# A change to a kernel

A Trainium2 kernel in raw Bass. Each change is traced through the code before it is run; then its result is given, and at the end why.

## The inputs

From the reference program:

~~~python
D_MODEL = 2048
BATCH = 1
SEQ = 256
DEPTH = 2
N_MEM = 256
EPS = 1e-6
SC_WIDTH = 1024
SC_KERNEL = 3
SSD_HEADS = 32
SSD_HEAD_DIM = 64
SSD_WIDTH = SSD_HEADS * SSD_HEAD_DIM
SSD_STATE = 128
SSD_GROUPS = 4
SSD_CONV = 4
SSD_CHUNK = 128
SSD_CONV_DIM = SSD_WIDTH + 2 * SSD_GROUPS * SSD_STATE
DT_MIN = 0.001
DT_MAX = 0.1
MLA_HEADS = 16
MLA_Q_RANK = 768
MLA_KV_RANK = 512
MLA_NOPE = 128
MLA_ROPE = 64
MLA_V = 128
MLA_WIDTH = MLA_HEADS * MLA_V
ROPE_THETA = 10000.0
Q_BLOCK = 128
MEM_HEADS = 4
MEM_HEAD_DIM = 128
MEM_WIDTH = MEM_HEADS * MEM_HEAD_DIM
EVEN_SPLITS = (SC_WIDTH, SC_WIDTH, SC_WIDTH, SC_WIDTH,
               SSD_WIDTH, SSD_CONV_DIM, SSD_HEADS, MEM_WIDTH, MEM_WIDTH)
EVEN_IN = sum(EVEN_SPLITS)
EVEN_OUT = SC_WIDTH + SSD_WIDTH + MEM_WIDTH
ODD_SPLITS = (MLA_Q_RANK, MLA_KV_RANK, MLA_ROPE, MLA_WIDTH, MEM_WIDTH, MEM_WIDTH)
ODD_IN = sum(ODD_SPLITS)
ODD_OUT = MLA_WIDTH + MEM_WIDTH
DEPTH_2 = 1
CHUNK = 64
N_MIXERS = 4
D_FF = 4 * D_MODEL
LRU_C = 8.0
def setup_inputs(seed=0):
    out = dict(first_inputs(seed))
    for name, value in second_inputs(seed + 1).items():
        if name != "x":
            out[name + "_2"] = value
    return out
def setup_inputs(seed=0):
    import zlib
    import numpy as np
    out = dict(_drawn_inputs(seed))
    spreads = {}
    factors = {'mem_norm_w': 8.0,
     'ssd_conv_b': 4.463,
     'norm1_w': 4.374,
     'mla_q_norm_w': 8.0,
     'mla_kv_norm_w': 6.811,
     'norm2_2': 3.304,
     'final_norm_2': 2.883,
     'ret_gn_gain_2': 5.112}
    for name, (base, spread) in spreads.items():
        noise = np.random.default_rng([zlib.crc32(name.encode()), seed]).standard_normal(out[name].shape)
        drawn = base * np.exp(spread * noise) if base else spread * noise
        out[name] = __import__('jax').numpy.asarray(drawn.astype(out[name].dtype))
    for name, factor in factors.items():
        out[name] = (out[name] * factor).astype(out[name].dtype)
    return out
~~~

## The kernel

This version passes the check below. Parts that the changes do not touch are left out, as marked.

~~~python
from contextlib import ExitStack
import numpy as np
import concourse.bass as bass
from concourse import mybir
P = 128
T = 256
D = 2048
EPS = 1e-6
AHEAD = 2
HALF = 8
F32 = mybir.dt.float32
F32R = mybir.dt.float32r
# ... lines 13 to 17 left out
MEM_SCALE = 128 ** -0.5
# ... lines 19 to 22 left out
PHASES = {
# ... lines 24 to 26 left out
    "ssd": ([16] * 12, 4),
    "out0": ([10] * 8, 4),
    "latent": ([16] * 4, 2),
    "latent_tail": ([16] * 3, 1),
    "memq": ([16] * 4, 2),
    "mla": ([6, 6, 6, 8, 8, 16, 8, 8], 8),
    "out1": ([10] * 8, 4),
    "ret_a": ([16] * 12, 4),
    "ret_out_a": ([16] * 4, 4),
    "ret_b": ([16] * 12, 4),
    "ret_out_b": ([16] * 4, 4),
}
for _b in range(FF_BLOCKS):
    PHASES[f"up{_b}"] = ([16] * 4, 4)
# ... lines 41 to 49 stand in the diff
STEPS = [n for n in ORDER if n not in ("latent_tail", "memq")]
STEPS[STEPS.index("latent"):STEPS.index("latent") + 1] = PARTS
VEC = {}
# ... lines 53 to 60 left out
CONST = {}
_at = 0
for _name, _n in (("ident", 128), ("ones", 128), ("upto", 128), ("after", 128)):
# ... lines 64 to 79 left out
def build(nc, streams, w_dt, vecs, consts, mla_mask, ret_tab, ret_decay, pos, x, mem, out):
    ctx = ExitStack()
    with ctx:
# ... lines 83 to 90 left out
        hs = sb("hs", [P, 16, 2, T], F32R)
# ... lines 92 to 94 left out
        kv = sb("kv", [P, 2048])
# ... lines 96 to 103 left out
        mx = ctx.enter_context(nc.psum_tensor("mx", [P, 6, 512], F32))
# ... lines 105 to 107 left out
        ident, ones, upto, after = (con[:, CONST[n][0]:CONST[n][1]] for n in ("ident", "ones", "upto", "after"))
        keys = kv[:, 0:1024].rearrange("p (n t) -> p n t", n=4)
        values = kv[:, 1024:2048].rearrange("p (m c) -> p m c", m=2)
# ... lines 111 to 123 left out
        outs_per = {f"down{b}": 2 for b in range(FF_BLOCKS)} | {"mem": 6, "ret_a": 10, "ret_b": 10} | {"gate_out": 8, "out0": 4, "out1": 4, "ret_out_a": 4, "ret_out_b": 4, "mla": 8}
        first_panel, first_out = {}, {}
        p0 = o0 = 0
        for name in STEPS:
# ... lines 128 to 130 left out
            o0 += outs_per.get(name, len(sizes)) * n
        def panels(name, i=0):
            return Count(first_panel[name], len(SHAPES[name][0]) if SHAPES[name][1] > 1 else 0, i)
        def outputs(name, i=0):
            return Count(first_out[name], outs_per.get(name, len(SHAPES[name][0])) if SHAPES[name][1] > 1 else 0, i)
# ... lines 136 to 147 left out
        def by_rows(name, j):
            return name.startswith("down") or (name in ("mem", "ret_a", "ret_b") and 4 <= j < 8)
# ... lines 150 to 164 left out
        names = """mem_rows0 mem_rows1 mem_rows2 mem_rows3 x_rows con_loaded vec_loaded wdt_loaded mem_squares mem_var mem_rsqrt mem_diag mem_row
# ... lines 166 to 168 left out
            x_spilled x_loaded acc_ready stat_ready var_ready rsqrt_ready h_hi h_ready conv_begun
# ... lines 170 to 173 left out
            angle_ready sin_ready mask_loaded latent_ready latent_squares latent_sums
            lat_scaled lat_hi lat_ready krope_ready
# ... lines 176 to 180 left out
        S = {n: sem(n) for n in names}
        block = ctx.enter_context(nc.Block())
        total_panels = p0
        def run(engine, name, body, first=0):
# ... lines 185 to 187 left out
                body(first)
            else:
                with engine.Fori(first, last) as i:
# ... lines 191 to 197 stand in the diff
        NEXT = {"out0": ([None], "norm1"), "out1": ([None, "final"], "final_norm1_2"), "ret_out_b": ([None], "norm2_2")}
        SQ = {n: 16 * k for k, n in enumerate(NEXT)}
        rows = gen[:, 0:4096].rearrange("p (r c) -> p r c", r=2)
# ... lines 201 to 213 left out
        rstd = wdt[:].rearrange("p a b -> p (a b)")[:, 0:258]
# ... lines 215 to 234 left out
        cosT, sinT, krA, krB, latr = carve(0, [256, 256, 256, 256, 2560])
        lraw = latr.rearrange("p (a t) -> p a t", a=10)
        lnv, lny, lnt, lrstd = carve(3584, [256] * 4)
        mq_m, mz_m, mt_m, qsq_, p_m, pt_m = carve(GEN, [512, 512, 512, 512, 1024, 1024])
        kvsq = xflat[:, 0:1024].rearrange("p (a t) -> p a t", a=4)
        qsq = [w.rearrange("p (a t) -> p a t", a=2) for w in (qsq_, gen[:, 3584:4096])]
        qn_, kn_, vt_, vrow_, zz_, zt_, qr, qro = carve(1024, [512] * 6 + [256] + [256])
        s_, pt_ = carve(GEN + 2432, [768, 768])
        mask = kv[:, 0:384]
        qn, kn, vtm = ([w[:, 0:256], w[:, 256:512]] for w in (qn_, kn_, vt_))
        ang, kk_, tt_ = lnv, lny, lnt
        pos_i = lrstd.bitcast(I32)
        rq, t12, q_r, k_r, vt_r, sd, dec, cs_r, th_r = carve(0, [512, 512, 512, 512, 512, 384, 384, 512, 512])
        o_r = kv[:, 0:1024].rearrange("p (a t) -> p a t", a=4)
        vrow_r = kv[:, 1024:2048].rearrange("p (k c) -> p k c", k=2)
# ... lines 250 to 252 left out
        up_t = [kv[:, 256 * k:256 * k + 256] for k in range(4)]
        up_v, up_y, up_n, rstd_sq = (kv[:, 256 * k:256 * k + 256] for k in range(4, 8))
# ... lines 255 to 300 left out
        def _(pool):
            pool.nop().then_inc(S["kv_free"], 1)
            def spill(i):
                pool.wait_ge(evacuated, outputs("mem", i)(5, 1 + NB))
                pool.wait_ge(S["keys_ready"], i * 1 + 1)
                pool.dma_start(kv_spill[i], kv[:]).then_inc(S["kv_spilled"], 16)
# ... lines 307 to 314 left out
            pool.dma_start(x_spill, xflat).then_inc(S["x_spilled"], 16)
            pool.wait_ge(S["x_spilled"], 16)
# ... lines 317 to 322 left out
            pool.dma_start(kv[:], kv_spill[0]).then_inc(S["kv_loaded"], 16)
            pool.dma_start(pos_i, pos).then_inc(S["pos_loaded"], 16)
            pool.wait_ge(S["h_ready"], 16)
            pool.dma_start(x_spill, xflat).then_inc(S["x_spilled"], 16)
            pool.wait_ge(S["x_spilled"], 32)
# ... lines 328 to 356 left out
        def _(act):
            A = nc.scalar.activation
            def split(name, i, j, h):
                it = part(name, i, j, h)
                if it:
                    c, p, s, a, b = it
                    act.wait_ge(loaded[c.slot(p, 4)], c.filled(p))
                    if h == 0 or (name in ("out0", "out1") and j % 2 == 0) or (name, j) == ("mla", 6) or (by_rows(name, j) and j != 7):
                        act.wait_ge(half_started, c.half(p - 2, h, 1))
                    w, hi, lo = weights(name, i, j + AHEAD, c, p, s, h, a, b)
                    A(hi, w, ACT.Copy).then_inc(hi_ready, 1)
            def copy_half(name, i, o, weight=1):
                c = outputs(name, i)
                act.wait_ge(output_ready, c(o, 1))
                A(half[:, c.slot(o, NB)], pj[:, c.slot(o, NB), 0:T], ACT.Copy).then_inc(half_copied, weight)
            def rows_out(name, i, r, dst, scale=1.0, sums=None):
                O = outputs(name, i)
                act.wait_ge(output_ready, O(4 + r, 1))
                A(dst, pj[:, O.slot(4 + r, NB)], ACT.Copy, scale=scale, accum_out=sums).then_inc(half_copied, 1)
                act.drain().then_inc(evacuated, 1)
            def rsqrt(k, v, y, weight=1):
                nc.scalar.preload_act_table_set(LOG_EXP)
                act.wait_ge(S["var_ready"], k)
                A(y, v, ACT.Ln)
                act.drain()
                A(y, y, ACT.Exp, scale=-0.5).then_inc(S["rsqrt_ready"], weight)
# ... lines 383 to 388 left out
            def row_rsqrt(k, var, rsqrt_):
# ... lines 390 to 392 left out
                A(rs4[:, 2 * k:2 * k + 2], rs4[:, 2 * k:2 * k + 2], ACT.Exp, scale=-0.5).then_inc(S[rsqrt_], 1)
            def hi_columns(g, dst, w):
                act.wait_ge(S["transposed"], g + 1)
                for u in range(2):
                    c = 2 * g + u
                    A(dst[:, c, 0], mx[:, g % 6, T * u:T * (u + 1)], ACT.Copy, scale=V(w, c)).then_inc(S["part_hi"], 1)
# ... lines 399 to 408 left out
            def mem_body(i):
                for j in range(8):
# ... lines 411 to 430 left out
                    for c in H0.get((i, j), ()):
                        act.wait_ge(S["x_normed"], c + 1)
                        A(hs[:, c, 0], x_norm[:, c], ACT.Copy).then_inc(S["x_hi"], 1)
# ... lines 434 to 440 left out
            def gate_body(i):
                for j in range(4):
                    if j == 1:
                        act.wait_ge(evacuated, outputs("gate", i)(0, 1 + NB))
                        A(th_g, z_g, ACT.Tanh, scale=0.5).then_inc(S["gate_tanh"], 1)
# ... lines 446 to 466 left out
            def residual(name, ppo):
                gains, column_gain = NEXT.get(name, ([], None))
                def body(i):
                    for j in range(len(SHAPES[name][0])):
# ... lines 471 to 475 left out
                        if j % ppo == ppo - 1:
# ... lines 477 to 482 left out
                            if column_gain:
                                A(hs[:, i * 4 + o, 0], xT[:, i * 4 + o], ACT.Copy,
                                  scale=dyn(column_gain, i, o)).then_inc(S["h_hi"], 1)
# ... lines 486 to 488 left out
            def mem_exp(c, heads, scores, probs, vh, values_):
                for u in range(heads):
                    A(vh[u].rearrange("p (m c) -> p m c", m=2), values_(u), ACT.Copy)
                    act.wait_ge(S["mem_shift"], c(u, 1))
                    for q in range(2):
                        A(probs[u][:, T * q:T * q + T], scores(u)[:, T * q:T * q + T], ACT.Exp, scale=MEM_SCALE,
                          bias=mstat[:, 4 * u + q:4 * u + q + 1], accum_out=mstat[:, 4 * u + 2 + q:4 * u + 3 + q])
                    act.drain().then_inc(S["mem_probs"], 1)
            def ssd_body(i):
                O = outputs("ssd", i)
                M = Count(0, 1, i)
                for j in range(12):
                    if 2 <= j <= 7:
                        w = VEC["ssd_conv"][0] + 5 * (j - 2)
                        act.wait_ge(evacuated, O(j - 1, 1 + NB))
                        A(th[j % 2], cp[j % 2][:, 0:256], ACT.Identity, scale=vec[:, bass.ds(i * 30 + w, 1)],
# ... lines 505 to 520 left out
                    if j >= 8:
                        act.wait_ge(evacuated, O(j - 1, 1 + NB))
                        A(sz[:, j - 8], cp[j % 2][:, 3:259], ACT.Tanh, scale=0.5).then_inc(S["z_tanh"], 1)
# ... lines 524 to 531 left out
                    split("ssd", i, j, 0)
# ... lines 533 to 535 left out
                    if j == 11:
                        rsqrt(i * 1 + 1, em[0][:, 0:256], em[0][:, 256:512])
                    copy_half("ssd", i, j)
                    if j == 11:
                        nc.scalar.preload_act_table_set(EXP_TANH)
                        act.wait_ge(evacuated, O(11, 1 + NB))
                        A(th0, cv0, ACT.Tanh, scale=0.5).then_inc(S["mz_tanh"], 1)
                    split("ssd", i, j, 1)
# ... lines 544 to 546 left out
            act.wait_ge(S["x_spilled"], 16)
            run(act, "ssd", ssd_body)
            residual("out0", 2)
            def lat_squares(k, dst, c, n):
                act.wait_ge(S["latent_ready"], k)
                A(dst, lraw[:, c:c + n], ACT.Square).then_inc(S["latent_squares"], 1)
            def lat_high(k, c, n):
# ... lines 554 to 585 stand in the diff
                    act.wait_ge(S["mem_pt"], M(u, 1))
                    A(pt_m[:, 512 * u:512 * u + 512], mx[:, 2 + u], ACT.Copy).then_inc(S["mem_pt_copied"], 1)
            def memq_body(i):
                name = f"memq{i}"
                M = Count(4, 2, i)
                for j in range(4):
                    if j == 3:
                        for u in range(2):
                            act.wait_ge(S["mem_shift"], M(u, 1))
                            for q in range(2):
                                A(p_m[:, 512 * u + T * q:512 * u + T * q + T], mx[:, u, T * q:T * q + T], ACT.Exp,
                                  scale=MEM_SCALE, bias=mstat[:, 4 * u + q:4 * u + q + 1],
# ... lines 598 to 624 stand in the diff
                for j in range(8):
                    if opening and j == 3:
                        mem_turned(1)
                    if j == 6:
                        act.wait_ge(S["mla_shift"], i * 1 + 1)
                        for u in range(2):
                            for q, a, b in ((0, 0, 128), (1, 128, 384)):
                                k = 2 * u + q
                                e = s_[:, 384 * u + a:384 * u + b]
                                A(e, e, ACT.Exp, scale=MLA_SCALE, bias=pstat[:, k:k + 1],
                                  accum_out=pstat[:, 4 + k:5 + k])
                        act.drain().then_inc(S["mla_probs"], 1)
                    if j == 3:
                        copy_half("mla", i, 3)
                    split("mla", i, j, 0)
                    if j == 3:
                        copy_half("mla", i, 4)
                    if j < 3:
                        copy_half("mla", i, j)
# ... lines 644 to 647 left out
                    if j == 5:
                        copy_half("mla", i, 6)
                    if j == 7:
# ... lines 651 to 653 left out
                        copy_half("mla", i, 7)
                    split("mla", i, j, 1)
                act.wait_ge(evacuated, O(7, 1 + NB))
                A(zt_, zz_, ACT.Tanh, scale=0.5).then_inc(S["mla_tanh"], 1)
# ... lines 658 to 660 left out
            def ret_body(name, first):
                def body(i, opening=False):
                    O = outputs(name, i)
                    for j in range(12):
                        if j == 9:
# ... lines 666 to 668 left out
                            A(kv[:, 0:1024], o_psum, ACT.Copy).then_inc(S["ret_o"], 1)
                        if j >= 9:
                            n = j - 9
                            act.wait_ge(evacuated, O(j - 3, 1 + NB))
                            A(th_r[:, T * (n % 2):T * (n % 2) + T], sg_r[:, n], ACT.Tanh,
                              scale=0.5).then_inc(S["ret_tanh"], 1)
                        if j == 10:
                            rsqrt(i * 1 + (NORM[name] + 1), vt_r[:, 0:256], vt_r[:, 256:512])
# ... lines 677 to 680 left out
                        if j < 4 or j >= 8:
                            copy_half(name, i, j if j < 4 else j - 2)
                        if j == 7:
                            for r in range(2):
                                rows_out(name, i, r, vrow_r[:, r], rstd[:, 256 + r:257 + r], v_sum[:, r:r + 1])
                        split(name, i, j, 1)
                        if opening and j == 0:
                            rsqrt(NORM["b_ret"] + 1, nv2, ny2, 2)
                    act.wait_ge(evacuated, O(9, 1 + NB))
                    A(th_r[:, T:2 * T], sg_r[:, 3], ACT.Tanh, scale=0.5).then_inc(S["ret_tanh"], 1)
# ... lines 691 to 693 left out
            for ph, first in (("ret_a", 0), ("ret_b", 4)):
# ... lines 695 to 698 left out
            for b in range(FF_BLOCKS):
# ... lines 700 to 709 left out
                def down_body(i):
# ... lines 711 to 719 left out
                    if name == LAST:
                        for r in range(2):
# ... lines 722 to 724 left out
                            if isinstance(i, int):
# ... lines 726 to 730 left out
                                A(fin[:, 4 + r:5 + r], fin[:, 4 + r:5 + r], ACT.Exp,
                                  scale=-0.5).then_inc(S["fin_rsqrt"], 1)
# ... lines 733 to 736 left out
                def fin_scale(r, n):
                    w = rows[:, r, 512 * n:512 * n + 512]
                    A(w, w, ACT.Copy, scale=fin[:, 2 + r:3 + r]).then_inc(S["fin_act"], 1)
# ... lines 740 to 744 left out
        def _(dve):
            v = nc.vector
            TT, TS, STT = v.tensor_tensor, v.tensor_scalar, v.scalar_tensor_tensor
            def split(name, i, j, h):
                it = part(name, i, j, h)
                if it:
                    c, p, s, a, b = it
                    dve.wait_ge(hi_ready, c.half(p, h))
                    w, hi, lo = weights(name, i, j + AHEAD, c, p, s, h, a, b)
                    TT(lo, w, hi.bitcast(F32), ALU.subtract).then_inc(split_ready, 1)
            def evac(name, i, o, dst, weight=1, scale=None, via=None):
                c = outputs(name, i)
                dve.wait_ge(half_copied, c(o, 1))
                k = c.slot(o, NB)
                if scale is None:
                    TT(dst, pj[:, k, T:2 * T], half[:, k], ALU.add).then_inc(evacuated, weight)
                else:
                    via = dst if via is None else via
                    TT(via, pj[:, k, T:2 * T], half[:, k], ALU.add)
                    dve.drain()
                    TT(dst, via, scale, ALU.mult).then_inc(evacuated, weight)
# ... lines 766 to 780 left out
            def variance(k, bank, n, vv, a=0, b=T):
                dve.wait_ge(S["stat_ready"], k)
                TS(vv, mx[:, bank, a:b], 1.0 / n, EPS, ALU.mult, ALU.add).then_inc(S["var_ready"], 1)
# ... lines 784 to 792 left out
            def row_inverse(k, rsqrt):
                dve.wait_ge(S[rsqrt], 1)
# ... lines 795 to 816 left out
            def h0_lo(cs):
                for c in cs:
                    dve.wait_ge(S["x_hi"], c + 1)
                    TT(hs[:, c, 1], x_norm[:, c], hs[:, c, 0].bitcast(F32), ALU.subtract).then_inc(S["h0_ready"], 1)
# ... lines 821 to 931 left out
            def residual(name, ppo, opp=1, x_all=None):
# ... lines 933 to 937 left out
                def body(i):
                    def column(gain, o):
                        return vec[:, bass.ds(i * 4 + (VEC[gain][0] + o), 1)]
                    for j in range(len(SHAPES[name][0])):
# ... lines 942 to 954 left out
                        if j % ppo == ppo - 1 and gains:
# ... lines 956 to 958 left out
                            if column_gain:
                                dve.wait_ge(S["h_hi"], i * 4 + (SQ[name] + o + 1))
                                STT(out=hs[:, i * 4 + o, 1], in0=xT[:, i * 4 + o], scalar=column(column_gain, o),
                                    in1=hs[:, i * 4 + o, 0].bitcast(F32), op0=ALU.mult,
                                    op1=ALU.subtract).then_inc(S["h_ready"], 1)
# ... lines 964 to 1000 left out
            def ssd_body(i):
# ... lines 1002 to 1005 left out
                def conv(n):
                    src, t3, t2 = cp[n % 2], cv[n % 2], th[n % 2]
# ... lines 1008 to 1039 left out
                for j in range(12):
# ... lines 1041 to 1050 left out
                    if j == 5:
                        dve.wait_ge(S["seg_ready"], i * 4 + 3)
                        TT(r0.rearrange("p (h d) -> p h d", h=8),
                           da[:, 1, bass.ds(i * 8, 8)].unsqueeze(2).to_broadcast([P, 8, 64]),
                           ones[:, 0:64].unsqueeze(1).to_broadcast([P, 8, 64]), ALU.mult).then_inc(S["eq_lhs"], 1)
# ... lines 1056 to 1096 left out
                    split("ssd", i, j, 0)
# ... lines 1098 to 1106 left out
                    if j == 11:
                        variance(i * 1 + 1, 5, 512, nrm[0])
                    evac("ssd", i, j, mq_s if j == 0 else cv0 if j == 11 else cp[(j - 1) % 2][:, 3:259])
                    if j < 11:
                        split("ssd", i, j, 1)
# ... lines 1112 to 1122 left out
                split("ssd", i, 11, 1)
# ... lines 1124 to 1127 left out
            dve.wait_ge(S["x_spilled"], 16)
            run(dve, "ssd", ssd_body)
# ... lines 1130 to 1135 left out
            def angles(j):
# ... lines 1137 to 1152 left out
                if j == 3:
                    dve.wait_ge(S["sin_ready"], 1)
                    TT(cosT, cosT, cosT, ALU.mult)
                    TS(sinT, sinT, V("sin_sign"), None, ALU.mult)
# ... lines 1157 to 1180 stand in the diff
                    TT(krB[a:a + 32], krA[b:b + 32], sinT[b:b + 32], ALU.mult)
                dve.drain()
                TT(krA, krA, cosT, ALU.mult)
                dve.drain()
                TT(krA, krA, krB, ALU.add)
                dve.drain()
                v.tensor_copy(krB[64:128], krA[64:128])
# ... lines 1188 to 1207 stand in the diff
            def lat_low(k, c, n):
                for t in range(n):
                    dve.wait_ge(S["lat_hi"], k + t + 1)
                    STT(out=lat[:, c + t, 1], in0=lraw[:, c + t], scalar=V("kv_norm", c + t),
                        in1=lat[:, c + t, 0].bitcast(F32), op0=ALU.mult, op1=ALU.subtract).then_inc(S["lat_ready"], 1)
            def lat_root(k):
                dve.wait_ge(S["rsqrt_ready"], k)
                newton(lnv, lny, lnt, lrstd)
# ... lines 1216 to 1224 left out
                hi_lo((yy[:, :, 0], yy[:, :, 1]), mt_m.rearrange("p (u t) -> p u t", u=2)
                      ).then_inc(S["y_mem"], 2)
            def memq_body(i):
# ... lines 1228 to 1268 stand in the diff
            def mla_gate(i):
                dve.wait_ge(S["mla_tanh"], i * 1)
                STT(out=zz_, in0=zt_, scalar=1.0, in1=zz_, op0=ALU.add, op1=ALU.mult)
# ... lines 1272 to 1276 left out
            def mla_body(i, opening=False):
                for j in range(8):
                    if j == 5:
                        if not opening:
# ... lines 1281 to 1289 left out
                        if opening:
# ... lines 1291 to 1301 left out
                    if j == 3:
                        evac("mla", i, 3, kn[0])
                    split("mla", i, j, 0)
                    if j == 3:
                        evac("mla", i, 4, kn[1])
                        dve.wait_ge(S["rope_turned"], i * 1 + 1)
                        TT(qr, qr, cosT, ALU.mult)
                        dve.drain()
                        TT(qr, qr, qro, ALU.add)
# ... lines 1311 to 1316 stand in the diff
                    split("mla", i, j, 1)
            mla_body(0, True)
            run(dve, "mla", mla_body, 1)
# ... lines 1320 to 1322 left out
            def ret_variance():
                dve.wait_ge(S["stat_ready"], NORM["b_ret"] + 1)
# ... lines 1325 to 1330 left out
            def ret_inverse():
                dve.wait_ge(S["rsqrt_ready"], NORM["b_ret"] + 1)
# ... lines 1333 to 1338 left out
                TT(rstd, ny2[:, 0:258], nt2[:, 0:258], ALU.mult)
# ... lines 1340 to 1342 left out
                for k in range(2):
                    TT(cs_r[:, T * k:T * k + T], cs_r[:, T * k:T * k + T], rstd[:, 0:T], ALU.mult)
            def ret_body(name, first):
                def body(i, opening=False):
# ... lines 1347 to 1350 left out
                    def rotate(src, dst):
                        dve.drain()
                        a, b = src[:, 0:256], src[:, 256:512]
# ... lines 1354 to 1434 left out
            for b in range(FF_BLOCKS):
                def up_body(i, opening=False):
                    for j in range(4):
# ... lines 1438 to 1442 left out
                        if opening and j == 0:
                            dve.wait_ge(S["rsqrt_ready"], NORM["b_mlp"] + 1)
# ... lines 1445 to 1513 left out
        def _(pe):
# ... lines 1515 to 1571 left out
            def whole(name, i, j, src, before={}, mid={}, o=None):
                panel(name, i, j, [(j if o is None else o, tiles(src, 0, 16), 0, True, True, 1)], before, mid)
# ... lines 1574 to 1597 left out
            def spread(ready, bank, done):
                pe.wait_ge(S[ready], 1)
                mm(mx[:, bank, 0:T], ones, diag, start=True, stop=True).then_inc(S[done], 1)
# ... lines 1601 to 1678 left out
            def two_panels(name, src, cut_, wait):
# ... lines 1680 to 1700 left out
            def square_sum(ready, n=1, rows=False, columns=True):
                pe.wait_ge(S["acc_ready"], ready)
                for k in range(n):
                    if rows:
                        for r in range(2):
                            ins = mm(mx[:, k, T + r:T + r + 1], acc[k][:, 128 * r:128 * r + 128], ones[:, 0:1],
                                     start=True, stop=True)
                    if columns:
                        ins = mm(mx[:, k, 0:T], ones, acc[k], start=True, stop=True)
                    ins.then_inc(S["stat_ready"], 1)
# ... lines 1711 to 1725 left out
            def ssd_body(i):
                O = outputs("ssd", i)
# ... lines 1728 to 1741 left out
                def scores():
# ... lines 1743 to 1750 left out
                def stat():
                    pe.wait_ge(S["ssd_summed"], i * 1 + 1)
                    mm(mx[:, 5, 0:T], ones, ssq[:, 0], start=True, stop=True).then_inc(S["stat_ready"], 1)
                for j in range(12):
                    whole("ssd", i, j, hs, mid={4: scores} if j == 2 else {9: yoff} if j == 10 else {15: stat} if j == 11 else {})
# ... lines 1756 to 1790 left out
            run(pe, "ssd", ssd_body)
            pe.wait_ge(S["y_ssd"], 12)
            residual("out0", 2, ys, {3: (S["y_mem"], 4)} | {16 + n: (S["y_ssd"], 13 + n) for n in range(4)}, late=(3,))
            def lat_sum(k, src):
                def sum_():
                    pe.wait_ge(S["latent_sums"], k)
                    mm(mx[:, 0, 0:T], ones, src, start=True, stop=True).then_inc(S["stat_ready"], 1)
                return sum_
            def turn_probs(i):
                M = Count(4, 2, i)
                for u in range(2):
                    pe.wait_ge(S["mem_scaled_probs"], M(u, 1))
                    mem_pt(p_m[:, 512 * u:512 * u + 512], 2 + u)
            def mem_values(i):
                M = Count(4, 2, i)
                for u in range(2):
                    pe.wait_ge(S["mem_pt_copied"], M(u, 1))
                    for m in range(2):
                        a = 256 * i + 128 * u
                        ins = mm(mx[:, 4 + u, 0:T], values[:, m, a:a + 128],
                                 pt_m[:, 512 * u + T * m:512 * u + T * m + T], start=m == 0, stop=m == 1)
                    ins.then_inc(S["mem_pv"], 1)
            def memq_body(i, inside):
                def scores():
                    pe.wait_ge(evacuated, outputs(f"memq{i}")(1, 1 + NB))
# ... lines 1816 to 1832 stand in the diff
                    mm(mx[:, 5, T * u:T * u + T], vrow_[:, 128 * u:128 * u + 128], pt_[:, 384 * u:384 * u + 256],
                       start=True, stop=False)
                    ins = mm(mx[:, 5, T * u + 128:T * u + 256], vrow_[:, T + 128 * u:T + 128 * u + 128],
                             pt_[:, 384 * u + 256:384 * u + 384], start=False, stop=True)
                ins.then_inc(S["mla_pv"], 1)
            def mla_body(i, opening=False):
                O = outputs("mla", i)
                kv_t, q_t, h_t = tiles(lat, 0, 4), tiles(lat, 4, 10), tiles(hs, 0, 16)
                def scores():
                    pe.wait_ge(S["qk_ready"], i * 1 + 1)
                    for u, kr_ in enumerate((krA, krB)):
# ... lines 1844 to 1869 left out
                inside = {5: {2: scores}, 7: {4: turned}}
                if opening:
                    inside |= {2: {3: lambda: turn_probs(1)}, 5: {0: lambda: mem_values(1), 2: scores}}
# ... lines 1873 to 1888 stand in the diff
            pe.wait_ge(S["y_mla"], 7)
            residual("out1", 2, ys, {18: (S["y_mla"], 8)})
            def ret_body(name, first):
                def body(i, opening=False):
                    def stat():
                        pe.wait_ge(S["ret_summed"], i * 1 + (first + 1))
                        mm(mx[:, 5, 0:T], ones, sq_r[:, 0], start=True, stop=True).then_inc(S["stat_ready"], 1)
# ... lines 1896 to 1904 left out
                    for j in range(12):
                        if opening and j == 0:
                            whole(name, i, j, hs, {15: (S["h_ready"], 32)}, {15: lambda: square_sum(2, 2, rows=True)})
                        elif j < 4:
                            whole(name, i, j, hs)
                        elif j < 8:
                            value_panel(name, i, j, hs)
                        else:
                            whole(name, i, j, hs, mid={12: pv} if j == 8 else {3: stat} if j == 10 else {}, o=j - 2)
# ... lines 1914 to 1920 left out
                if first == 0:
                    pe.wait_ge(S["h_ready"], 31)
                    body(0, True)
                run(pe, name, body, int(first == 0))
            for ph, first in (("ret_a", 0), ("ret_b", 4)):
# ... lines 1926 to 1929 left out
            def up_panel(name, i, j):
# ... lines 1931 to 1935 left out
                for n, t in enumerate(order):
# ... lines 1937 to 1939 left out
                    ins = mm(pj[:, k], w_hi[:, s + h, u], hs[:, t], start=n == 0, stop=False)
                    if u == 0:
                        ins.then_inc(half_started, 1)
                    ins = mm(pj[:, k, 0:T], w_lo[:, s + h, u], hs[:, t, 0], start=False, stop=n == 15)
                ins.then_inc(output_ready, 1)
            for b in range(FF_BLOCKS):
                def up_body(i, opening=False):
# ... lines 1947 to 1955 left out
                    for j in range(4):
                        if opening and j == 0:
                            whole("up0", i, j, hs, {15: (S["h_ready"], 48)}, {14: lambda: square_sum(3)})
# ... lines 1959 to 1962 left out
                if b == 0:
                    pe.wait_ge(S["h_ready"], 47)
# ... lines 1965 to 2041 left out
    for name, src in (("mem_norm", "mem_norm_w"), ("norm0", "norm0_w"), ("norm1", "norm1_w"), ("final", "final_norm_w"),
                      ("norm1_2", "norm1_2"), ("norm2_2", "norm2_2"), ("final_2", "final_norm_2"),
                      ("final_norm1_2", "final_norm_w"),
                      ("q_norm", "mla_q_norm_w"), ("kv_norm", "mla_kv_norm_w"), ("gn_gain", "ret_gn_gain_2"),
                      ("ssd_norm", "ssd_norm_w")):
# ... lines 2047 to 2097 left out
~~~

## The check

Each version is built for the chip and then run in the instruction-level simulator with its race detector on. The run must end, and the outputs must be finite and agree with the reference within bounds. A version can fail by a data race, a semaphore race, a deadlock, NaN or inf, wrong values, a read of memory that it has not written, or a refusal by the build. The simulator fills memory that was never written with NaN and refuses most reads of bytes that still belong to an earlier tile.

## Change 1, to the kernel above

~~~diff
--- before.py
+++ after.py
@@ -41,9 +41,9 @@
     PHASES[f"down{_b}"] = ([16] * 4, 4)
 ORDER = list(PHASES)
 PARTS = {
+    "latent_q": [("latent", 1, j) for j in range(4)] + [("latent_tail", 0, j) for j in range(2)],
+    "memq0": [("memq", 0, j) for j in range(4)],
     "latent_kv": [("latent", 0, j) for j in range(4)] + [("latent_tail", 0, 2)],
-    "memq0": [("memq", 0, j) for j in range(4)],
-    "latent_q": [("latent", 1, j) for j in range(4)] + [("latent_tail", 0, j) for j in range(2)],
     "memq1": [("memq", 1, j) for j in range(4)],
 }
 SHAPES = PHASES | {n: ([16] * len(p), 1) for n, p in PARTS.items()}
@@ -191,7 +191,7 @@
                     body(i)
             if last < n:
                 body(last)
-        NORM = {"ssd": 0, "b_latent": 4, "kv": 5, "q": 6, "b_final": 7, "b_ret": 8, "ret_a": 9, "ret_b": 13, "b_mlp": 17}
+        NORM = {"ssd": 0, "b_latent": 4, "q": 5, "kv": 6, "b_final": 7, "b_ret": 8, "ret_a": 9, "ret_b": 13, "b_mlp": 17}
         RES = ["gate_out", "out0", "out1", "ret_out_a", "ret_out_b"]
         RES = {n: 16 * k for k, n in enumerate(RES)}
         LAST = f"down{FF_BLOCKS - 1}"
@@ -554,32 +554,36 @@
                 act.wait_ge(S["lat_scaled"], k)
                 for t in range(c, c + n):
                     A(lat[:, t, 0], lraw[:, t], ACT.Copy, scale=V("kv_norm", t)).then_inc(S["lat_hi"], 1)
-            def latent_kv():
-                for j in range(5):
-                    split("latent_kv", 0, j, 0)
+            def latent_q():
+                for j in range(6):
+                    if j == 2:
+                        act.wait_ge(S["x_spilled"], 32)
+                        lat_squares(1, qsq[0], 4, 2)
+                    if j == 4:
+                        lat_squares(2, qsq[1], 6, 2)
+                    split("latent_q", 0, j, 0)
                     if j == 0:
                         rsqrt(NORM["b_latent"] + 1, nv, ny)
-                    copy_half("latent_kv", 0, j)
-                    split("latent_kv", 0, j, 1)
+                    copy_half("latent_q", 0, j)
+                    split("latent_q", 0, j, 1)
                     if j == 2:
                         act.wait_ge(S["angle_ready"], 1)
                         A(sinT, ang, ACT.Sin)
                         A(cosT, ang, ACT.Sin, scale=0.5)
                         act.drain().then_inc(S["sin_ready"], 1)
-                    if j == 3:
-                        act.wait_ge(S["x_spilled"], 32)
-                        lat_squares(1, kvsq, 0, 4)
-            def latent_q():
-                for j in range(6):
-                    if j == 2:
-                        lat_squares(2, qsq[0], 4, 2)
+            def latent_kv():
+                for j in range(5):
                     if j == 4:
-                        lat_squares(3, qsq[1], 6, 2)
-                    split("latent_q", 0, j, 0)
+                        lat_squares(4, kvsq, 0, 4)
+                    split("latent_kv", 0, j, 0)
+                    if j == 1:
+                        mem_turned(0)
+                    copy_half("latent_kv", 0, j)
+                    split("latent_kv", 0, j, 1)
                     if j == 0:
-                        mem_turned(0)
-                    copy_half("latent_q", 0, j)
-                    split("latent_q", 0, j, 1)
+                        lat_high(1, 4, 2)
+                        lat_high(2, 6, 2)
+                        lat_high(3, 8, 2)
             def mem_turned(i):
                 M = Count(4, 2, i)
                 for u in range(2):
@@ -598,27 +602,23 @@
                                   accum_out=mstat[:, 4 * u + 2 + q:4 * u + 3 + q])
                             act.drain().then_inc(S["mem_probs"], 1)
                     split(name, 0, j, 0)
-                    if i == 1 and j == 0:
-                        act.wait_ge(S["latent_sums"], 2)
-                        lat_squares(4, qsq[1], 8, 2)
+                    if i == 0 and j == 0:
+                        act.wait_ge(S["latent_sums"], 1)
+                        lat_squares(3, qsq[1], 8, 2)
                     copy_half(name, 0, j)
                     split(name, 0, j, 1)
-                    if i == 0 and j == 0:
+                    if i == 0 and j == 2:
+                        rsqrt(NORM["q"] + 1, lnv, lny)
+                    if i == 1 and j == 0:
                         rsqrt(NORM["kv"] + 1, lnv, lny)
-                    if i == 1 and j == 1:
-                        rsqrt(NORM["q"] + 1, lnv, lny)
-                    if i == 0 and j == 1:
-                        lat_high(1, 0, 4)
                     if i == 1 and j == 2:
-                        lat_high(2, 4, 2)
-                        lat_high(3, 6, 2)
-                        lat_high(4, 8, 2)
+                        lat_high(4, 0, 4)
                 act.wait_ge(evacuated, outputs(name)(3, 1 + NB))
                 A(mt_m, mz_m, ACT.Tanh, scale=0.5).then_inc(S["mz_tanh"], 1)
-            latent_kv()
+            latent_q()
             act.wait_ge(S["kv_loaded"], 16)
             memq_body(0)
-            latent_q()
+            latent_kv()
             memq_body(1)
             def mla_body(i, opening=False):
                 O = outputs("mla", i)
@@ -1157,24 +1157,19 @@
                     dve.drain()
                     TS(cosT, cosT, -2.0, 1.0, ALU.mult, ALU.add)
                     dve.drain()
-            def latent_kv():
-                for j in range(5):
-                    split("latent_kv", 0, j, 0)
+            def latent_q():
+                for j in range(6):
+                    split("latent_q", 0, j, 0)
                     if j == 0:
                         inverse_rms(NORM["b_latent"] + 1, 0, D, nv, ny, nt, rstd[:, 0:T])
-                    if j < 4:
-                        evac("latent_kv", 0, j, lraw[:, j], scale=rstd[:, 0:T], via=(krA, krB)[j % 2])
-                    else:
-                        evac("latent_kv", 0, j, krA, scale=rstd[:, 0:T])
-                    if j == 3:
+                    evac("latent_q", 0, j, lraw[:, 4 + j], scale=rstd[:, 0:T], via=(krA, krB)[j % 2])
+                    if j % 2:
                         dve.drain().then_inc(S["latent_ready"], 1)
-                    split("latent_kv", 0, j, 1)
+                    split("latent_q", 0, j, 1)
                     angles(j)
-                dve.wait_ge(S["latent_squares"], 1)
-                TT(kvsq[:, 0:2], kvsq[:, 0:2], kvsq[:, 2:4], ALU.add)
-                dve.drain()
-                TT(kvsq[:, 0], kvsq[:, 0], kvsq[:, 1], ALU.add)
-                dve.drain().then_inc(S["latent_sums"], 1)
+                    if j == 4:
+                        dve.wait_ge(S["latent_squares"], 2)
+                        TT(qsq[0], qsq[0], qsq[1], ALU.add).then_inc(S["latent_sums"], 1)
             def rotated_keys():
                 for h in range(4):
                     a, b = 32 * h, 32 * (h ^ 1)
@@ -1188,20 +1183,23 @@
                 v.memset(krB[0:64], 0.0)
                 dve.drain()
                 v.memset(krA[64:128], 0.0).then_inc(S["krope_ready"], 1)
-            def latent_q():
-                for j in range(6):
-                    if j == 2:
+            def latent_kv():
+                for j in range(5):
+                    if j == 3:
                         mem_gate(0)
-                    split("latent_q", 0, j, 0)
-                    evac("latent_q", 0, j, lraw[:, 4 + j], scale=rstd[:, 0:T])
-                    if j % 2:
+                    split("latent_kv", 0, j, 0)
+                    if j == 4:
+                        dve.wait_ge(S["latent_squares"], 4)
+                        TT(kvsq[:, 0:2], kvsq[:, 0:2], kvsq[:, 2:4], ALU.add)
+                        dve.drain()
+                        TT(kvsq[:, 0], kvsq[:, 0], kvsq[:, 1], ALU.add)
+                        dve.drain().then_inc(S["latent_sums"], 1)
+                    evac("latent_kv", 0, j, lraw[:, j] if j < 4 else krA, scale=rstd[:, 0:T])
+                    if j == 3:
                         dve.drain().then_inc(S["latent_ready"], 1)
-                    split("latent_q", 0, j, 1)
-                    if j == 0:
-                        rotated_keys()
-                    if j == 4:
-                        dve.wait_ge(S["latent_squares"], 3)
-                        TT(qsq[0], qsq[0], qsq[1], ALU.add).then_inc(S["latent_sums"], 1)
+                    split("latent_kv", 0, j, 1)
+                    if j < 3:
+                        lat_low(2 * j, 4 + 2 * j, 2)
             def lat_scale(c, n):
                 TT(lraw[:, c:c + n], lraw[:, c:c + n], lrstd.unsqueeze(1).to_broadcast([P, n, T]),
                    ALU.mult).then_inc(S["lat_scaled"], 1)
@@ -1228,41 +1226,37 @@
                 name = f"memq{i}"
                 M = Count(4, 2, i)
                 for j in range(4):
-                    if i == 1 and j == 1:
-                        variance(NORM["q"] + 1, 0, 768, lnv)
-                    if i == 1 and j == 3:
-                        lat_low(6, 6, 2)
                     if j == 3:
                         softmax_shift(M, 2, lambda u: mx[:, u])
                     split(name, 0, j, 0)
+                    if i == 1 and j == 0:
+                        variance(NORM["kv"] + 1, 0, 512, lnv)
                     if i == 0 and j == 0:
-                        variance(NORM["kv"] + 1, 0, 512, lnv)
-                    if i == 1 and j == 0:
-                        dve.wait_ge(S["latent_squares"], 4)
+                        dve.wait_ge(S["latent_squares"], 3)
                         TT(qsq[0], qsq[0], qsq[1], ALU.add)
                         dve.drain()
                         TT(qsq[0][:, 0], qsq[0][:, 0], qsq[0][:, 1], ALU.add)
                         dve.drain().then_inc(S["latent_sums"], 1)
+                    if i == 0 and j == 2:
+                        variance(NORM["q"] + 1, 0, 768, lnv)
                     if j == 3:
                         softmax_scale(M, 2, [p_m[:, 0:512], p_m[:, 512:1024]])
                     evac(name, 0, j, (mq_m, mz_m)[j // 2][:, T * (j % 2):T * (j % 2) + T], scale=rstd[:, 0:T])
                     split(name, 0, j, 1)
-                    if i == 0 and j == 1:
-                        lat_root(NORM["kv"] + 1)
-                        lat_scale(0, 4)
                     if i == 0 and j == 2:
-                        lat_low(0, 0, 4)
-                    if i == 1 and j == 1:
                         lat_root(NORM["q"] + 1)
                         for c in (4, 6, 8):
                             lat_scale(c, 2)
+                    if i == 1 and j == 0:
+                        rotated_keys()
+                    if i == 1 and j == 1:
+                        lat_root(NORM["kv"] + 1)
+                        lat_scale(0, 4)
                     if i == 1 and j == 2:
-                        lat_low(4, 4, 2)
-                    if i == 1 and j == 3:
-                        lat_low(8, 8, 2)
+                        lat_low(6, 0, 2)
+            latent_q()
+            memq_body(0)
             latent_kv()
-            memq_body(0)
-            latent_q()
             memq_body(1)
             dve.wait_ge(S["mask_loaded"], 16)
             s3 = s_.rearrange("p (u c) -> p u c", u=2)
@@ -1311,6 +1305,8 @@
                         dve.drain().then_inc(S["qk_ready"], 1)
                     elif j < 3:
                         evac("mla", i, j, (qn[0], qn[1], qr)[j])
+                        if opening and j == 1:
+                            lat_low(8, 2, 2)
                     elif j in (5, 7):
                         g = (j - 5) // 2
                         evac("mla", i, 6 + g, zz_[:, T * g:T * g + T], scale=rstd[:, 0:T])
@@ -1816,17 +1812,17 @@
                     for u in range(2):
                         mem_scores(mq_m[:, T * u:T * u + T], keys[:, i * 2 + u], u)
                 for j in range(4):
-                    whole(f"memq{i}", 0, j, hs, mid=inside if j == 0 else {12: scores} if j == 2 else {})
+                    whole(f"memq{i}", 0, j, hs, mid={12: scores} if j == 2 else inside.get(j, {}))
             pe.wait_ge(S["h_ready"], 15)
-            whole("latent_kv", 0, 0, hs, {15: (S["h_ready"], 16)}, {14: lambda: square_sum(1)})
-            for j in range(1, 5):
-                whole("latent_kv", 0, j, hs)
+            whole("latent_q", 0, 0, hs, {15: (S["h_ready"], 16)}, {14: lambda: square_sum(1)})
+            for j in range(1, 6):
+                whole("latent_q", 0, j, hs)
             pe.wait_ge(S["kv_loaded"], 16)
-            memq_body(0, {4: lat_sum(1, kvsq[:, 0])})
-            for j in range(6):
-                whole("latent_q", 0, j, hs, mid={8: lambda: turn_probs(0)} if j == 0 else
-                      {8: lambda: mem_values(0)} if j == 1 else {})
-            memq_body(1, {12: lat_sum(3, qsq[0][:, 0])})
+            memq_body(0, {1: {8: lat_sum(2, qsq[0][:, 0])}})
+            for j in range(5):
+                whole("latent_kv", 0, j, hs, mid={4: lambda: turn_probs(0)} if j == 1 else
+                      {4: lambda: mem_values(0)} if j == 2 else {})
+            memq_body(1, {0: {4: lat_sum(3, kvsq[:, 0])}})
             def mla_values(i):
                 pe.wait_ge(S["mla_pt_copied"], i * 1)
                 for u in range(2):
@@ -1873,16 +1869,19 @@
                 else:
                     inside |= {0: {4: lambda: mla_values(i)}}
                 for j in range(8):
+                    if opening and j == 3:
+                        pe.wait_ge(S["lat_ready"], 10)
                     if j == 4:
                         values_panel()
                         continue
+                    if opening and j == 5:
+                        pe.wait_ge(S["krope_ready"], 1)
                     panel("mla", i, j, (
                         [(0, q_t, 0, True, True, 1)], [(1, q_t, 0, True, True, 1)], [(2, q_t, 0, True, True, 1)],
                         [(3, kv_t, 0, True, True, 1), (4, kv_t, 4, True, True, 1)], None, [(6, h_t, 0, True, True, 1)],
                         [(7, h_t[0:8], 0, True, False, 1)], [(7, h_t[8:16], 0, False, True, 1)])[j],
                           mid=inside.get(j, {}))
-            pe.wait_ge(S["lat_ready"], 10)
-            pe.wait_ge(S["krope_ready"], 1)
+            pe.wait_ge(S["lat_ready"], 6)
             mla_body(0, True)
             run(pe, "mla", mla_body, 1)
             mla_values(8)
~~~

### Trace

1. The hunks in order.
   - PARTS order becomes latent_q, memq0, latent_kv, memq1. NORM swaps to q=5, kv=6.
   - ACT latent bodies: squares into `qsq` and `kvsq`, `lat_high` on `lat`, semaphores latent_ready, latent_squares, lat_scaled, lat_hi.
   - ACT memq_body: third q square moves to memq0, and the two rsqrt calls move.
   - DVE latent bodies: `lraw`, `krA`, `krB`, latent_sums, lat_low.
   - DVE memq_body: the q variance (mx bank 0) moves to memq0 j=2, the kv variance to memq1 j=0; roots, scales and rotated_keys move.
   - DVE mla_body: `lat_low(8, 2, 2)` at opening j=1.
   - PE: `inside` is now keyed by panel; lat_sum, turn_probs and mem_values move.
   - PE mla: waits lat_ready 6 first, 10 at j=3, krope_ready at j=5.

2. Order and norm counts. PE gives stat_ready from square_sum (5), then `lat_sum(2, ...)` in memq0 (6), then `lat_sum(3, ...)` in memq1 (7). The variances wait for NORM["q"]+1 = 6 and NORM["kv"]+1 = 7. ACT rsqrt runs b_latent, q, kv in the same order. The values agree.

3. latent_ready and latent_squares. DVE increments latent_ready at latent_q j=1, 3, 5 (1, 2, 3) and latent_kv j=3 (4). ACT waits 1 at j=2, 2 at j=4, 3 in memq0 j=0 and 4 in latent_kv j=4. latent_squares then reaches 1 to 4, and DVE waits 2, 3, 4. latent_sums goes 1, 2, 3: ACT waits 1 before rewriting `qsq[1]`, and PE waits 2 and 3. No cycle appears: at latent_q j=4 DVE waits for the second square, which ACT issued before its own j=4 split.

4. Does early use of `qsq[1]` = gen[:, 3584:4096] hit the angle work? If carve(0) lies in gen, it covers lnv and lny, which are `ang` and `kk_`. ACT reads `ang` at its j=2 and drains. It writes `qsq[1]` at j=4 after latent_ready 2, which DVE gives at j=3, after angles(2). The printed part of angles(3) touches only cosT and sinT; some angle lines are left out. In memq0 the rewritten `qsq[1]` is read by the DVE add before variance writes lnv, with drains between. No fault is printed here.

5. Does `kvsq` = xflat[:, 0:1024] now hit mq_m and mz_m if those lie there? ACT writes it after latent_ready 4, incremented at latent_kv j=3 after `mem_gate(0)`, the last use of the memq0 gate. PE reads `kvsq[:, 0]` in memq1 panel 0, and the kv variance waits for that result before evac 0 writes mq_m. This one is ordered.

6. lat_hi counts. ACT emits chunks 4,5 (1,2), 6,7 (3,4), 8,9 (5,6), 0..3 (7..10). DVE calls `lat_low(2 * j, 4 + 2 * j, 2)` for j=0, 1, 2, giving waits 1-2, 3-4, 5-6. Then `lat_low(6, 0, 2)` waits 7, 8 and `lat_low(8, 2, 2)` waits 9, 10. PE needs 6 for the first mla panels and 10 at j=3. DVE supplies 9 and 10 after evac 1, which needs PE only up to the start of panel 2, ahead of its wait for 10 at j=3, so PE does not block it. The last call reads lraw chunks 2 and 3, where kn_ lies; evac of kn[0] comes at j=3 and needs PE panel 3, which waits for lat_ready 10. The counts hold.

7. rotated_keys. `krA` is written by evac 4 of latent_kv, and rotated_keys follows at memq1 j=0 after two splits, variance and evac 0. It ends with krope_ready, which PE awaits before panel 5, where the scores use krA. It closes.

8. Memory attention. memq0 probabilities are turned in latent_kv panel 1 at tile 4 and copied by ACT at j=1 after its split; values come in panel 2 at tile 4, and mem_gate(0) follows at DVE j=3. Banks 2-3, then 4-5. Producer precedes consumer on each queue.

9. Bank 0 in memq0. PE writes mx[:, 0, 0:T] by lat_sum in panel 1 at tile 8. DVE reads it by `variance(NORM["q"] + 1, 0, 768, lnv)` at j=2, after `split(name, 0, j, 0)`. PE overwrites banks 0 and 1 in panel 2 at tile 12: `mem_scores(mq_m[:, T * u:T * u + T], keys[:, i * 2 + u], u)`, whose results are read as `mx[:, u]`. What makes the overwrite follow the read?

10. The wait in scores is `pe.wait_ge(evacuated, outputs(f"memq{i}")(1, 1 + NB))`, met by evac 1. DVE order around it is: evac 1, split(1, half 1), split(2, half 0), variance, evac 2. So the wait is satisfied before variance issues. Previously the kv variance stood at memq0 j=0 and the q variance at memq1 j=1 before evac 1, both covered by this wait; at j=2 the cover is gone.

11. Could the weight path order it? With AHEAD = 2, panel 2 was split at j=0 and panel 3 at j=1, so panel 2 needs nothing from DVE j=2. The split at j=2 is for the next phase's first panel, and ACT holds its half 0 behind `act.wait_ge(half_started, c.half(p - 2, h, 1))`, which is progress in panel 2 itself. That pushes the DVE read later, towards tile 12, rather than ahead of it. Output slot waits for panel 2 involve earlier evacuations only. var_ready goes to ACT, and no printed PE wait follows from it. The body of mem_scores is left out; its arguments carry no loop count to wait on.

12. The PE write and DVE read therefore touch the same bank and columns unordered. The Trainium skill's PSUM page says TensorE and VectorE on one bank and quadrant at once is a collision, to be guarded by semaphore. If the scores land first, the q variance is also computed from scores. In memq1 the kv variance at j=0 precedes evac 0, so that site is safe.

13. Weighing: the semaphore values, phase order and buffer reuse close, apart from the omitted lines. The one open pair is the bank 0 read at memq0 j=2 against the score matmuls of panel 2, unordered on every schedule and met well before any output is compared. The forecast is a data race; wrong values would be only its consequence.

Verdict before the run: it fails with a data race (chance of passing: 10 in 100).

### Result

The version failed with a data race.

~~~text
PsumBankConflict: PSUM bank conflict (core 0): DVE READ(mx) and the earlier PE WRITE(mx) both use PSUM bank 2, partitions 0-31, and nothing orders them: the earlier instruction is PE instruction #4473 and engine DVE is only synchronized with PE instructions through #4464.
Prior Instruction I-11048 :  PE Matmult out=[dt.float32@mx_set+256:[[3072, 128], [1, 256]]] in=[dt.float32@kv_set:[[2048, 128], [1, 256]], dt.float32@xT_set+128:[[4096, 128], [1, 128]]] start_tensor_calc=True stop_tensor_calc=True tile_size=(128, 128) tile_position=(0, 0)  update:S[mem_scores]++1
Current Instruction I-5687 : DVE TensorScalarPtr wait:S[stat_ready]>=6 out=[dt.float32@gen_set+3584:[[4610, 128], [1, 256]]] in=[dt.float32@mx_set:[[3072, 128], [1, 256]], 0.0013020833333333333, 0.000001] op0=AluOpType.mult reverse0=False op1=AluOpType.add reverse1=False apply_transpose=False is_tensor_scalar_addr=False is_scalar_tensor_tensor=False is_tensor_tensor_scan=False negate_second_output=False  update:S[var_ready]++1
~~~

## Trying a fix

Steps 9 to 12 found it. I-5687 is the q variance (`stat_ready`>=6, 1/768, `lnv`); I-11048, PE #4473, is the memq0 score matmul into `mx_set+256`, also in `mx` bank 0, reported as bank 2. Reading before evac 1 restores the cover of the `evacuated` wait.

~~~diff
--- before.py
+++ after.py
@@ -1238,5 +1238,5 @@
                         TT(qsq[0][:, 0], qsq[0][:, 0], qsq[0][:, 1], ALU.add)
                         dve.drain().then_inc(S["latent_sums"], 1)
-                    if i == 0 and j == 2:
+                    if i == 0 and j == 1:
                         variance(NORM["q"] + 1, 0, 768, lnv)
                     if j == 3:
~~~

The q sum is made in panel 1 at tile 8, from `latent_sums` 2 given at DVE j=0, so waiting for it before evac 1 closes no cycle. The scores wait for evac 1, hence for the read. `var_ready` keeps its order, and the DVE has finished with `qsq[1]` before `lnv` overwrites it. The remaining risk is a hidden second fault: `lat`, `mem_gate` and the opening mla lines are partly left out. Chance of passing: 83 in 100.

The patched version passed the check.

The pass confirms that the read placed before evac 1 is ordered against the scores in the simulator; the patched version was not run on a chip. It cures the fault. Evac 1 already needs the whole of panel 1, so no wait is added that it lacked. The change gives up only the variance's later place; phases and `rsqrt` stay. The kv variance in memq1 already precedes evac 1 and needs no mend.

## Why change 1 failed

The rule, in the message and in the Trainium skill's PSUM page: accesses by two engines to one bank and quadrant must be ordered, since they collide if they meet in time, disjoint columns included. A run on a chip could go wrong: accesses that meet raise an error and spoil reads, and scores landing first replace the sum (not run). Formerly the variances stood at memq0 j=0 and memq1 j=1, both before evac 1.

The trace in hindsight. Steps 9 to 11 decided it and hold: step 9 found the bank shared, step 10 found that evac 1 precedes the variance, and step 11 ruled out the weight path.

The message confirms step 4's condition, since `lnv` lies in `gen`, and that of step 5 for `mq_m`, since the scores read it from `xT`. It names the half of the bank that the variance does not read; step 12's same-column overlap belongs to the other score matmul of u=0, likely, as the body of `mem_scores` is left out. Step 11 also rests on the left-out panel code for `half_started`, and step 5 on the left-out body of `mem_gate`. The patched version keeps the new order of phases, so the doubts of steps 3 to 8 are settled for the simulator only.

To carry over. When a read of a PSUM bank moves to a later point in a phase, find the next write of that bank by another engine and check that some wait in front of that write can be met only after the read, not already by an earlier evacuation; disjoint columns of the bank do not help.
